# A change to a kernel

A Trainium2 kernel in Tile for eight cores. Each change is traced through the code before it is run; then its result is given, and at the end why.

## The inputs

From the reference program:

~~~python
D_MODEL = 1024
BATCH = 1
SEQ = 256
DEPTH = 1
DEC_BATCH = 1
DEC_SEQ = 256
PAST_LEN = 128
N_MOD = 6
D_SGU = D_MODEL
CHUNK = 128
SGU_HEADS = D_SGU // 128
SGU_HEAD_DIM = D_SGU // SGU_HEADS
D_POOL = D_MODEL
POOL_WINDOWS = (2, 4, 8, 16)
POOL_GROUPS = len(POOL_WINDOWS)
POOL_GROUP_DIM = D_POOL // POOL_GROUPS
N_BRANCH = 2
D_IN = 2 * D_SGU + D_POOL + N_BRANCH * D_MODEL
N_GROUPS = 4
EXPERTS_PER_GROUP = 8
N_EXPERTS = N_GROUPS * EXPERTS_PER_GROUP
TOP_K = 2
D_EXPERT = D_MODEL // 2
EXPERT_BLOCK = 128
ALPHA = (2.0 * DEPTH) ** 0.25
BETA = (8.0 * DEPTH) ** -0.25
LN_EPS = 1e-5
kernel_name = "hybrid_sgu_pool_hmoe_encoder"
_drawn_inputs = setup_float32
def setup_float32(seed: int = 0) -> dict:
    key = jax.random.key(0)
    ks = jax.random.split(key, 32)
    def nrm(k, shape, scale):
        return jax.random.normal(k, shape, jnp.float32) * scale
    L, D = DEPTH, D_MODEL
    return {
        "x_prompt": nrm(ks[0], (BATCH, SEQ, D), 1.0),
        "x_sample": nrm(ks[1], (DEC_BATCH, DEC_SEQ, D), 1.0),
        "c_prompt": nrm(ks[2], (BATCH, D), 1.0),
        "c_sample": nrm(ks[3], (DEC_BATCH, D), 1.0),
        "w_mod": nrm(ks[4], (L, D, N_MOD * D), 0.5 * D ** -0.5),
        "b_mod": nrm(ks[5], (L, N_MOD * D), 0.01),
        "w_in": nrm(ks[6], (L, D, D_IN), D ** -0.5),
        "b_in": nrm(ks[7], (L, D_IN), 0.01),
        "w_spatial": nrm(ks[8], (L, SGU_HEADS, CHUNK, CHUNK), CHUNK ** -0.5),
        "b_spatial": 1.0 + nrm(ks[9], (L, SGU_HEADS, CHUNK), 0.1),
        "sgu_g": 1.0 + nrm(ks[10], (L, D_SGU), 0.05),
        "sgu_b": nrm(ks[11], (L, D_SGU), 0.01),
        "w_pool": nrm(ks[12], (L, POOL_GROUPS, POOL_GROUP_DIM, POOL_GROUP_DIM), POOL_GROUP_DIM ** -0.5),
        "pool_scale": 1.0 + nrm(ks[13], (L, D_POOL), 0.05),
        "w_branch_a": nrm(ks[14], (L, D_SGU, D), D_SGU ** -0.5),
        "w_branch_b": nrm(ks[15], (L, D_POOL, D), D_POOL ** -0.5),
        "w_out": nrm(ks[16], (L, D, D), BETA * D ** -0.5),
        "ln1_g": 1.0 + nrm(ks[17], (L, D), 0.05),
        "ln1_b": nrm(ks[18], (L, D), 0.01),
        "w_router_group": nrm(ks[19], (L, D, N_GROUPS), D ** -0.5),
        "b_router_group": nrm(ks[20], (L, N_GROUPS), 0.01),
        "w_router_expert": nrm(ks[21], (L, D, N_EXPERTS), D ** -0.5),
        "b_router_expert": nrm(ks[22], (L, N_EXPERTS), 0.01),
        "w_exp_gate": nrm(ks[23], (L, N_EXPERTS, D, D_EXPERT), D ** -0.5),
        "w_exp_up": nrm(ks[24], (L, N_EXPERTS, D, D_EXPERT), D ** -0.5),
        "w_exp_down": nrm(ks[25], (L, N_EXPERTS, D_EXPERT, D), BETA * D_EXPERT ** -0.5),
        "ln2_g": 1.0 + nrm(ks[26], (L, D), 0.05),
        "ln2_b": nrm(ks[27], (L, D), 0.01),
    }
def setup_float32(seed=0):
    import zlib
    import numpy as np
    out = dict(_drawn_inputs(seed))
    spreads = {}
    factors = {'b_mod': 8.0,
     'b_in': 8.0,
     'b_spatial': 8.0,
     'sgu_g': 22.994,
     'sgu_b': 64.0,
     'pool_scale': 8.0,
     'ln1_b': 5.219,
     'b_router_group': 57.491,
     'b_router_expert': 51.264,
     'ln2_b': 6.241}
    for name, (base, spread) in spreads.items():
        noise = np.random.default_rng([zlib.crc32(name.encode()), seed]).standard_normal(out[name].shape)
        drawn = base * np.exp(spread * noise) if base else spread * noise
        out[name] = __import__('jax').numpy.asarray(drawn.astype(out[name].dtype))
    for name, factor in factors.items():
        out[name] = (out[name] * factor).astype(out[name].dtype)
    return out
def setup_inputs():
    return {k: jnp.asarray(v).astype(jnp.bfloat16) for k, v in setup_float32(0).items()}
~~~

## The kernel

This version passes the check below. Parts that the changes do not touch are left out, as marked.

~~~python
import numpy as np
import ml_dtypes
import concourse.bass as bass
from concourse import mybir
BF = mybir.dt.bfloat16
F32 = mybir.dt.float32
U32 = mybir.dt.uint32
ALU = mybir.AluOpType
ACT = mybir.ActivationFunctionType
AX = mybir.AxisListType
GROUPS = [list(range(8))]
ALL = ("core_a", "core_b", "hbm")
ALPHA = 2.0 ** 0.25
EPS = 1e-5
CAP = 128
SLOTS = 4 * CAP
def input_shard_spec():
    return {
# ... lines 19 to 22 left out
        "w_mod": (None, ALL, None),
        "w_spatial": (None, ALL, None, None),
        "b_spatial": (None, ALL, None),
# ... lines 26 to 30 left out
def _consts():
    p = np.arange(128)
    ident = np.eye(128, dtype=np.float32)
    pair = 0.5 * (p[:, None] % 64 == p[None, :] % 64)
    tri = (p[:, None] < 64) & (p[:, None] < (p[None, :] % 64))
    onesh = np.repeat((p[:, None] < 64), 128, axis=1)
    c1 = np.concatenate([ident, pair, tri, onesh], axis=1).astype(ml_dtypes.bfloat16)
# ... lines 38 to 43 left out
            mt[gi, t, t] -= 1.0
    mt = mt.reshape(4, 2, 128, 256).transpose(0, 2, 1, 3).astype(ml_dtypes.bfloat16)
    return c1, np.ascontiguousarray(mt)
def kernel(tc, ins, outs):
    nc = tc.nc
    PE, DVE, AC, POOL, SP = nc.tensor, nc.vector, nc.scalar, nc.gpsimd, nc.sync
    pid = nc.partition_id()
    c1_np, mt_np = _consts()
    c1_d = nc.inline_tensor(c1_np, "const_c1")
    mt_d = nc.inline_tensor(mt_np, "const_mt")
# ... lines 54 to 97 stand in the diff
        wpl = T([128, 4, 2, 256], BF, "wpl")
        wbb = T([128, 8, 128], BF, "wbb")
        wba = T([128, 8, 128], BF, "wba")
        wout = T([128, 8, 1024], BF, "wout")
        lnp = T([128, 4, 512], BF, "lnp")
        wrg = T([128, 2, 16], BF, "wrg")
        wre = T([128, 2, 128], BF, "wre")
# ... lines 105 to 204 stand in the diff
        dall = T([128, 8, 512], BF, "dall")
        aall = T([128, 8, 512], BF, "aall")
        mrec = T([128, 8, 64], BF, "mrec")
# ... lines 208 to 263 stand in the diff
        vmv = T([128, 4, 2], F32, "vmv")
# ... lines 265 to 277 stand in the diff
                PE.matmul(pd[:, s * 256 : (s + 1) * 256], zp[:, 2 * s + a], mt[:, a], start=(a == 0), stop=(a == 1))
# ... lines 279 to 311 stand in the diff
        DVE.tensor_copy(out=wsT[:], in_=pws[:, 0:128])
        vr = vrec[:].rearrange("p r (t c) -> p r t c", c=2)
        mu = T([128, 4], F32, "mu")
        DVE.tensor_reduce(out=mu[:], in_=vr[:, :, :, 0].rearrange("p r t -> p t r"), axis=AX.X, op=ALU.add)
        DVE.tensor_scalar(out=mu[:], in0=mu[:], scalar1=0.125, scalar2=None, op0=ALU.mult)
        dmu = T([128, 8, 4], F32, "dmu")
        DVE.tensor_tensor(out=dmu[:], in0=vr[:, :, :, 0], in1=mu[:].unsqueeze(1).broadcast_to([128, 8, 4]), op=ALU.subtract)
        DVE.tensor_tensor(out=dmu[:], in0=dmu[:], in1=dmu[:], op=ALU.mult)
        DVE.tensor_tensor(out=dmu[:], in0=dmu[:], in1=vr[:, :, :, 1], op=ALU.add)
        rs = T([128, 4], F32, "rs")
        DVE.tensor_reduce(out=rs[:], in_=dmu[:].rearrange("p r t -> p t r"), axis=AX.X, op=ALU.add)
        DVE.tensor_scalar(out=rs[:], in0=rs[:], scalar1=0.125, scalar2=EPS, op0=ALU.mult, op1=ALU.add)
        POOL.tensor_tensor(out=rs[:], in0=rs[:], in1=mhalf[:], op=ALU.pow)
        vln = T([128, 4, 128], BF, "vln")
        for t in range(4):
# ... lines 327 to 332 stand in the diff
            PE.matmul(pmx[:, t * 128 : (t + 1) * 128], ones1[:], rv[:, 256:384], start=False, stop=True)
# ... lines 334 to 367 stand in the diff
                PE.matmul(pt[h * 64 : (h + 1) * 64, :], mrec[:, k], wout[:, k, h * 512 : (h + 1) * 512], start=(k == 0), stop=(k == 7),
                          tile_position=(0, 64 * h))
        wlast = T([128, 2, 4096], BF, "wlast")
        wu.append(wlast[:, 0].rearrange("p (h j f) -> p h j f", h=2, j=4))
        wd.append(wlast[:, 1].rearrange("p (c f) -> p c f", c=4))
        load_gu(wu[3], "w_exp_up", 3)
        load_dn(wd[3], 3)
        h2all = T([128, 8, 512], BF, "h2all")
        grec = T([128, 8, 32], F32, "grec")
        frec = T([128, 8, 512], BF, "frec")
        orec = T([128, 8, 512], BF, "orec")
        es2 = contextlib.ExitStack()
        cc = es2.enter_context(
            tc.collective(replica_groups=GROUPS, shared_outs=[t[:] for t in (h2all, grec, frec, orec)], sems=4, stream="c2"))
        r1 = T([128, 512], F32, "r1")
        DVE.tensor_tensor(out=r1[:], in0=pt[:], in1=modb[:, 0], op=ALU.mult)
        DVE.scalar_tensor_tensor(out=r1[:], in0=xt[:], scalar=ALPHA, in1=r1[:], op0=ALU.mult, op1=ALU.add)
        mean1, rstd1 = pair_stats(r1[:], "l1")
        x1 = T([128, 512], F32, "x1")
        DVE.scalar_tensor_tensor(out=x1[:], in0=r1[:], scalar=mean1, in1=lnp[:, 0], op0=ALU.subtract, op1=ALU.mult)
        DVE.scalar_tensor_tensor(out=x1[:], in0=x1[:], scalar=rstd1, in1=lnp[:, 1], op0=ALU.mult, op1=ALU.add)
# ... lines 389 to 403 stand in the diff
            PE.transpose(pht[:, j * 128 : (j + 1) * 128], hv[:, j], identf[:])
        h2T = T([128, 4, 2, 2, 64], F32, "h2T")
        phv = pht[:].rearrange("p (j h t) -> p j h t", j=4, h=2)
# ... lines 407 to 419 stand in the diff
        gix = T([128, 8], U32, "gix")
        DVE.max_index(out=gix[:], in_max=gm8[:], in_values=lgp[:])
        gixf = T([128, 1], F32, "gixf")
        DVE.tensor_copy(out=gixf[:], in_=gix[:, 0:1])
        gmask = T([128, 4], F32, "gmask")
        DVE.tensor_scalar(out=gmask[:], in0=iota8[:, 0:4], scalar1=gixf[:], scalar2=None, op0=ALU.is_equal)
        ngm = T([128, 1], F32, "ngm")
        DVE.tensor_scalar(out=ngm[:], in0=gm8[:, 0:1], scalar1=-1.0, scalar2=None, op0=ALU.mult)
        eg = T([128, 4], F32, "eg")
        gsum = T([128, 1], F32, "gsum")
        AC.activation(eg[:], L[:, 0:4], ACT.Exp, bias=ngm[:], accum_out=gsum[:])
        les = T([128, 4, 8], F32, "les")
        DVE.tensor_tensor(out=les[:], in0=L[:, 4:36].rearrange("p (g e) -> p g e", g=4), in1=gmask[:].unsqueeze(2).broadcast_to([128, 4, 8]), op=ALU.mult)
        lsel = T([128, 8], F32, "lsel")
        DVE.tensor_reduce(out=lsel[:], in_=les[:].rearrange("p g e -> p e g"), axis=AX.X, op=ALU.add)
        t8 = T([128, 8], F32, "t8")
        DVE.max(out=t8[:], in_=lsel[:])
        tix = T([128, 8], U32, "tix")
        DVE.max_index(out=tix[:], in_max=t8[:], in_values=lsel[:])
        tixf = T([128, 2], F32, "tixf")
        DVE.tensor_copy(out=tixf[:], in_=tix[:, 0:2])
        dlt = T([128, 1], F32, "dlt")
        DVE.tensor_tensor(out=dlt[:], in0=t8[:, 1:2], in1=t8[:, 0:1], op=ALU.subtract)
        e1 = T([128, 1], F32, "e1")
        AC.activation(e1[:], dlt[:], ACT.Exp)
        den = T([128, 1], F32, "den")
        DVE.scalar_tensor_tensor(out=den[:], in0=e1[:], scalar=1.0, in1=gsum[:], op0=ALU.add, op1=ALU.mult)
        w01 = T([128, 2], F32, "w01")
        DVE.reciprocal(out=w01[:, 0:1], in_=den[:])
        DVE.tensor_tensor(out=w01[:, 1:2], in0=w01[:, 0:1], in1=e1[:], op=ALU.mult)
        g8a = T([128, 8], F32, "g8a")
        DVE.tensor_scalar(out=g8a[:], in0=iota8, scalar1=tixf[:, 0:1], scalar2=w01[:, 0:1], op0=ALU.is_equal, op1=ALU.mult)
        g8b = T([128, 8], F32, "g8b")
        DVE.tensor_scalar(out=g8b[:], in0=iota8, scalar1=tixf[:, 1:2], scalar2=w01[:, 1:2], op0=ALU.is_equal, op1=ALU.mult)
        DVE.tensor_tensor(out=g8a[:], in0=g8a[:], in1=g8b[:], op=ALU.add)
# ... lines 455 to 462 stand in the diff
        DVE.tensor_scalar(out=msk[:], in0=mine[:], scalar1=0.0, scalar2=None, op0=ALU.is_gt)
# ... lines 464 to 477 stand in the diff
        slot = T([128, 8], F32, "slot")
        DVE.tensor_reduce(out=slot[:], in_=sl[:], axis=AX.X, op=ALU.add)
        DVE.tensor_scalar(out=slot[:], in0=slot[:], scalar1=-1.0, scalar2=None, op0=ALU.add)
        wtok = T([128, 8], F32, "wtok")
        DVE.tensor_reduce(out=wtok[:], in_=mine[:], axis=AX.X, op=ALU.add)
        oh = T([128, 8, SLOTS], BF, "oh")
        for r in range(8):
            DVE.tensor_scalar(out=oh[:, r], in0=iota_s[:], scalar1=slot[:, r : r + 1], scalar2=None, op0=ALU.is_equal)
        h2v = h2all[:].rearrange("p r (m j) -> p r j m", j=4)
        xg = T([128, 8, SLOTS], BF, "xg")
        for j in range(4):
            pg = [PS("pg0"), PS("pg1")]
            for r in range(8):
                for h in range(2):
# ... lines 492 to 518 stand in the diff
            sg = sb.tile([128, 4 * CAP], BF, name="sg", bufs=2)
            AC.activation(sg[:], pgt[:, 0 : 4 * CAP], ACT.Silu)
            hid = sb.tile([128, 4, CAP], BF, name="hid", bufs=2)
            DVE.tensor_tensor(out=hid[:].rearrange("p f c -> p (f c)"), in0=sg[:], in1=put[:, 0 : 4 * CAP], op=ALU.mult)
            hids[e] = hid
        def down(e):
            for n in range(2):
                py = PS("py")
                for f in range(4):
                    PE.matmul(py[0:CAP, :], hids[e][:, f], wd[e][:, f, n * 512 : (n + 1) * 512], start=(f == 0), stop=(f == 3))
                if n == 0:
                    DVE.tensor_copy(out=y[:, e, 0:512], in_=py[0:CAP, :])
# ... lines 531 to 536 stand in the diff
        down(3)
        fs = T([128, 8, 512], BF, "fs")
        for s in range(8):
            pf = PS("pf")
            for e in range(4):
                for h in range(2):
                    PE.matmul(pf[h * 64 : (h + 1) * 64, :], stm[:, e, s * 64 : (s + 1) * 64], y[:, e, h * 512 : (h + 1) * 512], start=(e == 0), stop=(e == 3),
                              tile_position=(0, 64 * h))
            if s % 2 == 0:
                DVE.tensor_copy(out=fs[:, s], in_=pf[:])
            else:
                AC.copy(fs[:, s], pf[:])
        alltoall(cc, 2, frec[:], fs[:])
        pF = PS("pF")
        for r in range(8):
            PE.matmul(pF[:], ident, frec[:, r], start=(r == 0), stop=(r == 7))
        r2 = T([128, 512], F32, "r2")
        DVE.tensor_tensor(out=r2[:], in0=pF[:], in1=modb[:, 3], op=ALU.mult)
        DVE.scalar_tensor_tensor(out=r2[:], in0=x1[:], scalar=ALPHA, in1=r2[:], op0=ALU.mult, op1=ALU.add)
        mean3, rstd3 = pair_stats(r2[:], "l3")
        DVE.scalar_tensor_tensor(out=r2[:], in0=r2[:], scalar=mean3, in1=lnp[:, 2], op0=ALU.subtract, op1=ALU.mult)
        o = T([128, 512], BF, "o")
        DVE.scalar_tensor_tensor(out=o[:], in0=r2[:], scalar=rstd3, in1=lnp[:, 3], op0=ALU.mult, op1=ALU.add)
        allgather(cc, 3, orec[:], o[:])
        es2.close()
        for s in range(2):
            for h in range(2):
                eng = SP if h == 0 else AC
                eng.dma_start(out=outs[s][0].rearrange("(r t) d -> t r d", t=32)[:, :, h * 512 : (h + 1) * 512],
                              in_=orec[h * 64 + s * 32 : h * 64 + s * 32 + 32])
~~~

## The check

Each version is built for the chip and then run in the instruction-level simulator with its race detector on. The run must end, and the outputs must be finite and agree with the reference within bounds. A version can fail by a data race, a semaphore race, a deadlock, NaN or inf, wrong values, a read of memory that it has not written, or a refusal by the build. The simulator fills memory that was never written with NaN and refuses most reads of bytes that still belong to an earlier tile. Tile gives a tile its slot at its first write; tiles of one tag take their slots in the order in which the code first writes them, while other ready work may be reordered; a deadlock over slots is found when the kernel is built.

## Change 1, to the kernel above

~~~diff
--- before.py
+++ after.py
@@ -54,44 +54,49 @@
     import contextlib
     es = contextlib.ExitStack()
     with es:
+        es.enter_context(tc.manual_schedule(engines={
+            mybir.EngineType.PE, mybir.EngineType.DVE, mybir.EngineType.Activation, mybir.EngineType.Pool, mybir.EngineType.SP}))
         sb = es.enter_context(tc.tile_pool(name="sb", bufs=1))
         psp = es.enter_context(tc.tile_pool(name="ps", bufs=1, space=bass.MemoryType.PSUM))
         SHARE = dict(
-            xrec="A", orec="A", hT="B", frec="B", dall="C", xg="C", fs="C", aall="D", oh="D",
-            wmod="WM", h2all="WM", win="W2", swt="W2", y="W2", wout="WO", wlast="WO",
-            wpl="P1", mod2r="P1", wpT="P2", stm="P2", h2T="P1",
-            tA="R", r1="R", r2="R", tB="R2", h2f="R2", wbb="R3", wba="R4", x1="R4", iota_s="R3", aT="S4",
-            wpb="R5", wrow="R5", xn="S1", h2b="S1", xnT="S2", o="S2", dT="S3", mg="S3", zp="S4",
-            gv="S5", vln="S6",
+            xrec="A", frec="A", dall="C", xg="C", fs="C", aall="D", oh="D",
+            wmod="WM", h2all="WM", win="W2", orec="W2", wout="WO", wlast="WO",
+            wpl="P1", h2T="P1", wpT="P2", stm="P2", tA="R", r1="R", r2="R", tB="R2", h2f="R2",
+            wbb="R3", iota_s="R3", wba="R4", x1="R4", wpb="R5", wrow="R5", xn="S1", h2b="S1",
+            dT="S3", mg="S3", zp="S4", aT="S4", xs="S2", o="S2",
         )
         def T(shape, dt=F32, name=None):
             return sb.tile(list(shape), dt, name=name, tag=SHARE.get(name, name))
         def PS(name, dt=F32, shape=None, tag="ps", bufs=8):
             return psp.tile(shape or ([128, 512] if dt == F32 else [128, 1024]), dt, name=name, tag=tag, bufs=bufs)
+        F16 = mybir.dt.float16
         cT = T([128, 2], BF, "cT")
+        xt = T([128, 512], BF, "xt")
+        c1 = T([128, 512], BF, "c1")
+        wmod = T([128, 6144], BF, "wmod")
+        AC.dma_start(out=c1[:], in_=c1_d[:, :])
         SP.dma_start(out=cT[:, 0:1], in_=ins["c_prompt"].rearrange("o p -> p o"))
         SP.dma_start(out=cT[:, 1:2], in_=ins["c_sample"].rearrange("o p -> p o"))
-        xt = T([128, 512], BF, "xt")
         for h in range(2):
             for s, nm in enumerate(("x_prompt", "x_sample")):
-                AC.dma_start(out=xt[h * 64 + s * 32 : h * 64 + s * 32 + 32, :], in_=ins[nm][0, :, h * 512 : (h + 1) * 512])
-        c1 = T([128, 512], BF, "c1")
-        AC.dma_start(out=c1[:], in_=c1_d[:, :])
-        wmod = T([128, 6144], BF, "wmod")
-        for i in range(3):
-            cut = (0, 704, 1408, 2048)
-            SP.dma_start(out=wmod[:, cut[i] : cut[i + 1]], in_=ins["w_mod"][0, :, cut[i] : cut[i + 1]])
+                (AC if h == 0 else SP).dma_start(out=xt[h * 64 + s * 32 : h * 64 + s * 32 + 32, :], in_=ins[nm][0, :, h * 512 : (h + 1) * 512])
+        for i in range(2):
+            SP.dma_start(out=wmod[:, 1024 * i : 1024 * i + 1024], in_=ins["w_mod"][0, :, 1024 * i : 1024 * i + 1024])
+        win = T([128, 5, 8, 128], BF, "win")
+        winv = ins["w_in"][0].rearrange("(k p) (m c) -> m p k c", p=128, m=5)
+        def load_win(m, n=4):
+            w = 8 // n
+            return [SP.dma_start(out=win[:, m, w * i : w * i + w], in_=winv[m][:, w * i : w * i + w, bass.ds(pid * 128, 128)]) for i in range(n)]
+        load_win(1, 2)
+        load_win(2, 2)
         rows = T([64, 128], BF, "rows")
         SP.dma_start(out=rows[0:48, :], in_=ins["b_mod"][0].rearrange("(a b) -> a b", b=128))
         SP.dma_start(out=rows[48:53, :], in_=ins["b_in"][0].rearrange("(m c) -> m c", m=5)[:, bass.ds(pid * 128, 128)])
         SP.dma_start(out=rows[53:61, :], in_=ins["pool_scale"][0].rearrange("(a b) -> a b", b=128))
-        win = T([128, 5, 8, 128], BF, "win")
-        winv = ins["w_in"][0].rearrange("(k p) (m c) -> m p k c", p=128, m=5)
-        def load_win(m):
-            return [SP.dma_start(out=win[:, m, 2 * i : 2 * i + 2], in_=winv[m][:, 2 * i : 2 * i + 2, bass.ds(pid * 128, 128)]) for i in range(4)]
-        load_win(1)
-        load_win(2)
         rv = T([1, 384], BF, "rv")
+        SP.dma_start(out=rv[:, 256:384], in_=ins["b_spatial"][0])
+        SP.dma_start(out=rv[:, 0:128], in_=ins["b_in"][0:1, bass.ds(1024 + pid * 128, 128)])
+        SP.dma_start(out=rv[:, 128:256], in_=ins["b_in"][0:1, bass.ds(2048 + pid * 128, 128)])
         wsp = T([128, 128], BF, "wsp")
         sgb = T([128, 2, 128], BF, "sgb")
         mt = T([128, 2, 256], BF, "mt")
@@ -105,100 +110,51 @@
         rbr = T([1, 36], BF, "rbr")
         wg, wu, wd = [], [], []
         for e in range(4):
-            wg.append(T([128, 2, 4, 512], BF, f"wg{e}"))
+            wg.append(T([128, 2, 4, 512], BF, f"wg{e}")[:])
             if e < 3:
-                wu.append(T([128, 2, 4, 512], BF, f"wu{e}"))
-                wd.append(T([128, 4, 1024], BF, f"wd{e}"))
+                wu.append(T([128, 2, 4, 512], BF, f"wu{e}")[:])
+                wd.append(T([128, 4, 1024], BF, f"wd{e}")[:])
         def later_loads_1():
-            SP.dma_start(out=rv[:, 256:384], in_=ins["b_spatial"][0])
-            SP.dma_start(out=rv[:, 0:128], in_=ins["b_in"][0:1, bass.ds(1024 + pid * 128, 128)])
-            SP.dma_start(out=rv[:, 128:256], in_=ins["b_in"][0:1, bass.ds(2048 + pid * 128, 128)])
-            r = []
-            for m in (0, 3, 4):
-                r += load_win(m)
+            r = load_win(0) + load_win(3) + load_win(4)
             SP.dma_start(out=mt[:], in_=mt_d[bass.ds(pid // 2, 1)].rearrange("g p a t -> p (g a) t"))
             SP.dma_start(out=wsp[:], in_=ins["w_spatial"][0, 0])
             SP.dma_start(out=sgb[:, 0], in_=ins["sgu_g"][0:1, :].broadcast_to([128, 128]))
             SP.dma_start(out=sgb[:, 1], in_=ins["sgu_b"][0:1, :].broadcast_to([128, 128]))
+            for i in range(8):
+                SP.dma_start(out=wmod[:, 2048 + 512 * i : 2560 + 512 * i], in_=ins["w_mod"][0, :, 2048 + 512 * i : 2560 + 512 * i])
             for g in range(4):
                 SP.dma_start(out=wpl[:, g], in_=ins["w_pool"][0, g].rearrange("(a p) c -> p a c", p=128))
             for w_, nm in ((wbb, "w_branch_b"), (wba, "w_branch_a")):
                 for i in range(4):
                     SP.dma_start(out=w_[:, 2 * i : 2 * i + 2], in_=ins[nm][0].rearrange("(k p) c -> p k c", p=128)[:, 2 * i : 2 * i + 2])
-            cut = [2048 + 683 * i for i in range(6)] + [6144]
-            for i in range(6):
-                SP.dma_start(out=wmod[:, cut[i] : cut[i + 1]], in_=ins["w_mod"][0, :, cut[i] : cut[i + 1]])
+            for k in range(8):
+                for c in range(2):
+                    SP.dma_start(out=wout[:, k, c * 512 : c * 512 + 512], in_=ins["w_out"][0, k * 128 : (k + 1) * 128, c * 512 : c * 512 + 512])
             for i, nm in enumerate(("ln1_g", "ln1_b", "ln2_g", "ln2_b")):
                 for h in range(2):
                     SP.dma_start(out=lnp[h * 64 : (h + 1) * 64, i], in_=ins[nm][0:1, h * 512 : (h + 1) * 512].broadcast_to([64, 512]))
-            wov = ins["w_out"][0].rearrange("(k p) c -> p k c", p=128)
-            for k in range(0, 8, 2):
-                for c in ((0, 352), (352, 704), (704, 1024)):
-                    SP.dma_start(out=wout[:, k : k + 2, c[0] : c[1]], in_=wov[:, k : k + 2, c[0] : c[1]])
             SP.dma_start(out=wrg[:], in_=ins["w_router_group"][0].rearrange("(h p j) c -> p h (j c)", p=128, j=4))
             SP.dma_start(out=wre[:], in_=ins["w_router_expert"][0].rearrange("(h p j) c -> p h (j c)", p=128, j=4))
             SP.dma_start(out=rbr[:, 0:4], in_=ins["b_router_group"][0:1, :])
             SP.dma_start(out=rbr[:, 4:36], in_=ins["b_router_expert"][0:1, :])
             for e in range(4):
-                load_gu(wg[e][:], "w_exp_gate", e)
+                load_gu(wg[e], "w_exp_gate", e)
                 if e < 3:
-                    load_gu(wu[e][:], "w_exp_up", e)
-                    load_dn(wd[e][:], e)
+                    load_gu(wu[e], "w_exp_up", e)
+                    load_dn(wd[e], e)
             return r
         def load_gu(t_, nm, e):
             v = ins[nm][0][bass.ds(pid + 8 * e, 1)].rearrange("e (h p j) f -> p (e h) (j f)", p=128, j=4)
             tv = t_.rearrange("p h j f -> p h (j f)")
             for h in range(2):
-                for a, b in ((0, 704), (704, 1376), (1376, 2048)):
-                    SP.dma_start(out=tv[:, h, a:b], in_=v[:, h, a:b])
+                for a in range(0, 2048, 512):
+                    SP.dma_start(out=tv[:, h, a : a + 512], in_=v[:, h, a : a + 512])
         def load_dn(t_, e):
             v = ins["w_exp_down"][0][bass.ds(pid + 8 * e, 1)].rearrange("e (p c) f -> p (e c f)", c=4)
             tv = t_.rearrange("p c f -> p (c f)")
-            cut = (0, 704, 1376, 2048, 2752, 3424, 4096)
-            for i in range(6):
-                SP.dma_start(out=tv[:, cut[i] : cut[i + 1]], in_=v[:, cut[i] : cut[i + 1]])
-        ident = c1[:, 0:128]
-        tri = c1[:, 256:384]
-        onesh = c1[:, 384:512]
-        identf = T([128, 128], F32, "identf")
-        pairf = T([128, 128], F32, "pairf")
-        DVE.tensor_copy(out=identf[:], in_=ident)
-        DVE.tensor_copy(out=pairf[:], in_=c1[:, 128:256])
-        ones1 = T([1, 128], BF, "ones1")
-        DVE.memset(ones1[:], 1.0)
-        ones1f = T([1, 128], F32, "ones1f")
-        DVE.memset(ones1f[:], 1.0)
-        iota_p = T([128, 4], F32, "iota_p")
-        POOL.iota(iota_p[:], pattern=[[CAP, 4]], base=0, channel_multiplier=1, allow_small_or_imprecise_dtypes=True)
-        iota8t = T([128, 8], F32, "iota8t")
-        POOL.iota(iota8t[:], pattern=[[1, 8]], base=0, channel_multiplier=0, allow_small_or_imprecise_dtypes=True)
-        iota8 = iota8t[:]
-        mhalf = T([128, 4], F32, "mhalf")
-        DVE.memset(mhalf[:], -0.5)
-        def pair_stats(src, nm):
-            st = T([128, 6], F32, nm + "_st")
-            DVE.bn_stats(out=st[:], in_=src)
-            mv = T([128, 2], F32, nm + "_mv")
-            DVE.bn_aggr(out=mv[:], in_=st[:])
-            pm = PS(nm + "_pm")
-            PE.matmul(pm[:, 0:2], pairf[:], mv[:], start=True, stop=True)
-            mean = T([128, 2], F32, nm + "_mean")
-            DVE.tensor_copy(out=mean[:], in_=pm[:, 0:2])
-            dm = T([128, 1], F32, nm + "_dm")
-            DVE.tensor_tensor(out=dm[:], in0=mv[:, 0:1], in1=mean[:, 0:1], op=ALU.subtract)
-            var = T([128, 1], F32, nm + "_var")
-            DVE.scalar_tensor_tensor(out=var[:], in0=dm[:], scalar=dm[:], in1=mean[:, 1:2], op0=ALU.mult, op1=ALU.add)
-            rstd = T([128, 1], F32, nm + "_rstd")
-            DVE.tensor_scalar(out=var[:], in0=var[:], scalar1=EPS, scalar2=None, op0=ALU.add)
-            POOL.tensor_tensor(out=rstd[:], in0=var[:], in1=mhalf[:, 0:1], op=ALU.pow)
-            return mean[:, 0:1], rstd[:]
-        def allgather(cc, i, dst, src):
-            inc = cc.remote_dma_broadcast_einops(dst, src, remote_sem=cc.sems[i], repeat="R p f -> S p R f")
-            cc.wait_inc(cc.sems[i], inc, acquire=[dst])
-        def alltoall(cc, i, dst, src):
-            inc = cc.remote_dma_broadcast_einops(dst, src, remote_sem=cc.sems[i], rearrange="R p S f -> S p R f")
-            cc.wait_inc(cc.sems[i], inc, acquire=[dst])
-        xrec = T([128, 8, 512], BF, "xrec")
+            for a in range(0, 4096, 512):
+                SP.dma_start(out=tv[:, a : a + 512], in_=v[:, a : a + 512])
+        xrec = T([128, 2, 8, 8, 32], BF, "xrec")
         mod1_rec = T([128, 8, 32], F32, "mod1_rec")
         mod2_rec = T([128, 8, 64], F32, "mod2_rec")
         vrec = T([128, 8, 8], F32, "vrec")
@@ -208,56 +164,104 @@
         recs = [xrec, mod1_rec, mod2_rec, vrec, dall, aall, mrec]
         es1 = contextlib.ExitStack()
         cc = es1.enter_context(
-            tc.collective(replica_groups=GROUPS, shared_outs=[t[:] for t in recs], sems=len(recs), stream="c1"))
-        X_X, X_M1, X_M2, X_V, X_D, X_A, X_MG = range(7)
+            tc.collective(replica_groups=GROUPS, shared_outs=[t[:] for t in recs], sems=len(recs) + 1, stream="c1"))
+        X_X, X_M1, X_M2, X_V, X_D, X_A, X_MG, X_X2 = range(8)
+        def allgather(cc, i, dst, src):
+            inc = cc.remote_dma_broadcast_einops(dst, src, remote_sem=cc.sems[i], repeat="R p f -> S p R f")
+            cc.wait_inc(cc.sems[i], inc, acquire=[dst])
+        def alltoall(cc, i, dst, src):
+            inc = cc.remote_dma_broadcast_einops(dst, src, remote_sem=cc.sems[i], rearrange="R p S f -> S p R f")
+            cc.wait_inc(cc.sems[i], inc, acquire=[dst])
+        ident = c1[:, 0:128]
+        tri = c1[:, 256:384]
+        onesh = c1[:, 384:512]
+        identf = T([128, 128], F32, "identf")
+        pairf = T([128, 128], F32, "pairf")
+        ident16 = T([64, 64], F16, "ident16")
+        ones1 = T([1, 128], BF, "ones1")
+        DVE.memset(ones1[:], 1.0)
+        ones1f = T([1, 128], F32, "ones1f")
+        DVE.memset(ones1f[:], 1.0)
+        epsr = T([1, 2], F32, "epsr")
+        DVE.memset(epsr[:, 0:1], 0.0)
+        DVE.memset(epsr[:, 1:2], EPS)
+        mhalf = T([128, 4], F32, "mhalf")
+        DVE.memset(mhalf[:], -0.5)
+        z32 = T([128, 32], BF, "z32")
+        DVE.memset(z32[:], 0.0)
+        lgp = T([128, 8], F32, "lgp")
+        DVE.memset(lgp[:, 4:8], -3.0e38)
+        iota_p = T([128, 4], F32, "iota_p")
+        POOL.iota(iota_p[:], pattern=[[CAP, 4]], base=0, channel_multiplier=1, allow_small_or_imprecise_dtypes=True)
+        iota8t = T([128, 8], F32, "iota8t")
+        POOL.iota(iota8t[:], pattern=[[1, 8]], base=0, channel_multiplier=0, allow_small_or_imprecise_dtypes=True)
+        iota8 = iota8t[:]
+        iota_e = T([128, 4], F32, "iota_e")
+        POOL.iota(iota_e[:], pattern=[[CAP, 4]], base=1, channel_multiplier=0, allow_small_or_imprecise_dtypes=True)
+        iota_s = T([128, SLOTS], F16, "iota_sx")
+        POOL.iota(iota_s[:], pattern=[[1, SLOTS]], base=0, channel_multiplier=0, allow_small_or_imprecise_dtypes=True)
+        def pair_stats(src, nm):
+            pm = PS(nm + "_pm")
+            PE.matmul(pm[:, 0:2], ones1f[:], epsr[:], start=True, stop=False)
+            st = T([128, 6], F32, nm + "_st")
+            DVE.bn_stats(out=st[:], in_=src)
+            mv = T([128, 2], F32, nm + "_mv")
+            DVE.bn_aggr(out=mv[:], in_=st[:])
+            PE.matmul(pm[:, 0:2], pairf[:], mv[:], start=False, stop=True)
+            mean = T([128, 2], F32, nm + "_mean")
+            DVE.tensor_copy(out=mean[:], in_=pm[:, 0:2])
+            dm = T([128, 1], F32, nm + "_dm")
+            DVE.tensor_tensor(out=dm[:], in0=mv[:, 0:1], in1=mean[:, 0:1], op=ALU.subtract)
+            var = T([128, 1], F32, nm + "_var")
+            DVE.scalar_tensor_tensor(out=var[:], in0=dm[:], scalar=dm[:], in1=mean[:, 1:2], op0=ALU.mult, op1=ALU.add)
+            rstd = T([128, 1], F32, nm + "_rstd")
+            POOL.tensor_tensor(out=rstd[:], in0=var[:], in1=mhalf[:, 0:1], op=ALU.pow)
+            return mean[:, 0:1], rstd[:]
         th = T([128, 2], F32, "th")
         AC.activation(th[:], cT[:], ACT.Tanh, scale=0.5)
         sc_f = T([128, 2], F32, "sc_f")
+        silc = T([128, 2], BF, "silc")
         DVE.scalar_tensor_tensor(out=sc_f[:], in0=th[:], scalar=1.0, in1=cT[:], op0=ALU.add, op1=ALU.mult)
-        silc = T([128, 2], BF, "silc")
         DVE.tensor_scalar(out=silc[:], in0=sc_f[:], scalar1=0.5, scalar2=None, op0=ALU.mult)
-        pcol = PS("pcol", BF)
-        PE.transpose(pcol[:, 0:61], rows[0:61, :], c1[0:61, 0:61])
-        col = T([128, 61], F32, "col")
-        DVE.tensor_copy(out=col[:], in_=pcol[:, 0:61])
-        def mod_part(m0, n, nm):
-            pm = PS(nm + "_ps")
-            for m in range(n):
-                PE.matmul(pm[:, 2 * m : 2 * m + 2], wmod[:, (m0 + m) * 128 : (m0 + m + 1) * 128], silc[:], start=True, stop=True)
-            part = T([128, 2 * n], F32, nm + "_part")
-            last = DVE.tensor_copy(out=part[:], in_=pm[:, 0 : 2 * n])
-            if m0 == 0:
-                for d in later_loads_1():
-                    tc.add_manual_dep(d.ins, last.ins.name, mybir.DependencyInfo(mybir.DependencyClass.Sync, mybir.DependencyReason.DATA), reason="order")
-            rec = mod1_rec if m0 == 0 else mod2_rec
-            allgather(cc, X_M1 if m0 == 0 else X_M2, rec[:], part[:])
-            tot = T([128, n, 2], F32, nm + "_tot")
-            DVE.tensor_reduce(out=tot[:].rearrange("p a b -> p (a b)"), in_=rec[:].rearrange("p r c -> p c r"), axis=AX.X, op=ALU.add)
-            DVE.tensor_tensor(out=tot[:], in0=tot[:], in1=col[:, m0 : m0 + n].unsqueeze(2).broadcast_to([128, n, 2]), op=ALU.add)
-            return tot
+        DVE.tensor_copy(out=pairf[:], in_=c1[:, 128:256])
+        pm1 = PS("mod1_ps")
+        for m in range(16):
+            PE.matmul(pm1[:, 2 * m : 2 * m + 2], wmod[:, m * 128 : (m + 1) * 128], silc[:], start=True, stop=True)
         mean0, rstd0 = pair_stats(xt[:], "l0")
         xn = T([128, 512], BF, "xn")
         DVE.tensor_scalar(out=xn[:], in0=xt[:], scalar1=mean0, scalar2=rstd0, op0=ALU.subtract, op1=ALU.mult)
+        part1 = T([128, 32], F32, "part1")
+        AC.copy(part1[:], pm1[:, 0:32])
+        allgather(cc, X_M1, mod1_rec[:], part1[:])
+        pcol = PS("pcol", BF)
+        PE.transpose(pcol[:, 0:61], rows[0:61, :], c1[0:61, 0:61])
         pxt = PS("pxt", BF)
         for j in range(4):
             PE.transpose(pxt[:, j * 128 : (j + 1) * 128], xn[:, j * 128 : (j + 1) * 128], ident)
-        xnT = T([128, 512], BF, "xnT")
-        DVE.tensor_copy(out=xnT[:], in_=pxt[:, 0:512])
-        mod1 = mod_part(0, 16, "mod1")
-        allgather(cc, X_X, xrec[:], xnT[:])
-        DVE.tensor_scalar(out=mod1[:, 8:16], in0=mod1[:, 8:16], scalar1=1.0, scalar2=None, op0=ALU.add)
-        hT = T([128, 8, 2, 8, 32], BF, "hT")
-        xr = xrec[:].rearrange("p r (j h s t) -> p r j h s t", j=4, h=2, s=2)
+        xnT = T([128, 2, 8, 32], BF, "xnT")
+        DVE.tensor_copy(out=xnT[:].rearrange("p s c t -> p c s t"), in_=pxt[:, 0:512].rearrange("p (c s t) -> p c s t", c=8, s=2))
+        col = T([128, 61], F32, "col")
+        AC.copy(col[:], pcol[:, 0:61])
+        bcol = T([128, 2], F32, "bcol")
+        AC.mul(bcol[:], col[:, 51:53], 0.5)
+        DVE.tensor_copy(out=identf[:], in_=ident)
+        DVE.tensor_copy(out=ident16[:], in_=c1[0:64, 0:64])
+        mod1f = T([128, 16, 2], F32, "mod1f")
+        DVE.tensor_reduce(out=mod1f[:].rearrange("p a b -> p (a b)"), in_=mod1_rec[:].rearrange("p r c -> p c r"), axis=AX.X, op=ALU.add)
+        mod1 = T([128, 2, 2, 8], BF, "mod1")
+        for i in range(2):
+            for h in range(2):
+                DVE.tensor_tensor(out=mod1[:, i].rearrange("p s (j h) -> p h j s", h=2)[:, h], in0=mod1f[:, i * 8 + 4 * h : i * 8 + 4 * h + 4],
+                                  in1=col[:, i * 8 + 4 * h : i * 8 + 4 * h + 4].unsqueeze(2).broadcast_to([128, 4, 2]), op=ALU.add)
+        xs = T([128, 2, 8, 32], BF, "xs")
         for s in range(2):
-            for k in range(8):
-                src, sc_, sh_ = xr[:, :, k % 4, k // 4, s, :], mod1[:, 8 + k, s : s + 1], mod1[:, k, s : s + 1]
-                if k % 2 == 0:
-                    DVE.tensor_scalar(out=hT[:, k, s], in0=src, scalar1=sc_, scalar2=sh_, op0=ALU.mult, op1=ALU.add)
-                elif k == 7:
-                    POOL.tensor_scalar(out=hT[:, k, s], in0=src, scalar1=sc_, scalar2=sh_, op0=ALU.mult, op1=ALU.add)
-                else:
-                    AC.activation(hT[:, k, s], src, ACT.Identity, scale=sc_, bias=sh_)
-        hTf = hT[:].rearrange("p k s r t -> p k (s r t)")
+            scv = mod1[:, 1, s].unsqueeze(2).broadcast_to([128, 8, 32])
+            shv = mod1[:, 0, s].unsqueeze(2).broadcast_to([128, 8, 32])
+            DVE.scalar_tensor_tensor(out=xs[:, s], in0=scv, scalar=1.0, in1=xnT[:, s], op0=ALU.add, op1=ALU.mult)
+            last = DVE.tensor_tensor(out=xs[:, s], in0=xs[:, s], in1=shv, op=ALU.add)
+            allgather(cc, X_X if s == 0 else X_X2, xrec[:, s].rearrange("p r c t -> p r (c t)"), xs[:, s].rearrange("p c t -> p (c t)"))
+        for d in later_loads_1():
+            tc.add_manual_dep(d.ins, last.ins.name, mybir.DependencyInfo(mybir.DependencyClass.Sync, mybir.DependencyReason.DATA), reason="order")
         gv = T([128, 4, 128], BF, "gv")
         zp = T([128, 4, 128], BF, "zp")
         vst = T([128, 4, 6], F32, "vst")
@@ -265,13 +269,25 @@
         for t in range(4):
             ps = PS("pvp")
             for k in range(8):
-                PE.matmul(ps[:, 0:256], hTf[:, k, t * 128 : (t + 1) * 128], win[:, 1:3, k, :], start=(k == 0), stop=False)
+                PE.matmul(ps[:, 0:256], xrec[:, t // 2, 4 * (t % 2) : 4 * (t % 2) + 4, 2 * (k % 4) + k // 4, :], win[:, 1:3, k, :], start=(k == 0), stop=False)
             PE.matmul(ps[:, 0:256], ones1[:], rv[:, 0:256], start=False, stop=True)
             AC.activation(gv[:, t], ps[:, 0:128], ACT.Gelu_apprx_tanh)
             DVE.tensor_copy(out=zp[:, t], in_=ps[:, 128:256])
             DVE.bn_stats(out=vst[:, t], in_=gv[:, t])
             DVE.bn_aggr(out=vmv[:, t], in_=vst[:, t])
         allgather(cc, X_V, vrec[:], vmv[:].rearrange("p t c -> p (t c)"))
+        uT = T([128, 512], BF, "uT")
+        gt = T([128, 2, 512], BF, "gt")
+        def proj(m):
+            ps = PS("pug")
+            for s in range(2):
+                for k in range(8):
+                    PE.matmul(ps[:, s * 256 : (s + 1) * 256], win[:, m, k], xrec[:, s, :, 2 * (k % 4) + k // 4, :], start=(k == 0), stop=(k == 7))
+            if m == 0:
+                AC.activation(uT[:], ps[:], ACT.Gelu_apprx_tanh, bias=col[:, 48:49])
+            else:
+                AC.activation(gt[:, m - 3], ps[:], ACT.Tanh, bias=bcol[:, m - 3 : m - 2], scale=0.5)
+        proj(0)
         pd = PS("pd")
         for s in range(2):
             for a in range(2):
@@ -279,33 +295,6 @@
         dT = T([128, 512], BF, "dT")
         DVE.tensor_copy(out=dT[:], in_=pd[:])
         allgather(cc, X_D, dall[:], dT[:])
-        uT = T([128, 512], BF, "uT")
-        gt = T([128, 2, 512], BF, "gt")
-        bcol = T([128, 2], F32, "bcol")
-        DVE.tensor_scalar(out=bcol[:], in0=col[:, 51:53], scalar1=0.5, scalar2=None, op0=ALU.mult)
-        for m in (0, 3, 4):
-            ps = PS("pug")
-            for k in range(8):
-                PE.matmul(ps[:], win[:, m, k], hTf[:, k], start=(k == 0), stop=(k == 7))
-            if m == 0:
-                AC.activation(uT[:], ps[:], ACT.Gelu_apprx_tanh, bias=col[:, 48:49])
-            else:
-                AC.activation(gt[:, m - 3], ps[:], ACT.Tanh, bias=bcol[:, m - 3 : m - 2], scale=0.5)
-        wpT = T([128, 4, 2, 256], BF, "wpT")
-        for g in range(4):
-            pw = PS("pw", BF)
-            for b in range(2):
-                for a in range(2):
-                    PE.transpose(pw[:, b * 256 + a * 128 : b * 256 + (a + 1) * 128], wpl[:, g, a, b * 128 : (b + 1) * 128], ident)
-            for b in range(2):
-                DVE.tensor_scalar(out=wpT[:, g, b], in0=pw[:, b * 256 : (b + 1) * 256], scalar1=col[:, 53 + 2 * g + b : 54 + 2 * g + b], scalar2=None, op0=ALU.mult)
-        wpb = T([128, 8, 128], BF, "wpb")
-        for g in range(4):
-            pw = PS("pw2")
-            for a in range(2):
-                for b in range(2):
-                    PE.matmul(pw[:, a * 128 : (a + 1) * 128], wpT[:, g, b, a * 128 : (a + 1) * 128], wbb[:, 2 * g + b], start=(b == 0), stop=(b == 1))
-            AC.copy(wpb[:, 2 * g : 2 * g + 2].rearrange("p a c -> p (a c)"), pw[:, 0:256])
         pws = PS("pws", BF)
         PE.transpose(pws[:, 0:128], wsp[:], ident)
         wsT = T([128, 128], BF, "wsT")
@@ -327,6 +316,7 @@
             DVE.tensor_scalar(out=vln[:, t], in0=gv[:, t], scalar1=mu[:, t : t + 1], scalar2=rs[:, t : t + 1], op0=ALU.subtract, op1=ALU.mult)
         DVE.tensor_tensor(out=vln[:], in0=vln[:], in1=sgb[:, 0].unsqueeze(1).broadcast_to([128, 4, 128]), op=ALU.mult)
         DVE.tensor_tensor(out=vln[:], in0=vln[:], in1=sgb[:, 1].unsqueeze(1).broadcast_to([128, 4, 128]), op=ALU.add)
+        proj(3)
         pmx = PS("pmx")
         for t in range(4):
             PE.matmul(pmx[:, t * 128 : (t + 1) * 128], vln[:, t], wsT[:], start=True, stop=False)
@@ -334,34 +324,63 @@
         aT = T([128, 512], BF, "aT")
         DVE.tensor_tensor(out=aT[:], in0=pmx[:], in1=uT[:], op=ALU.mult)
         allgather(cc, X_A, aall[:], aT[:])
-        mod2 = mod_part(16, 32, "mod2")
-        DVE.tensor_scalar(out=mod2[:, 16:24], in0=mod2[:, 16:24], scalar1=1.0, scalar2=None, op0=ALU.add)
-        DVE.tensor_scalar(out=mod2[:, 0:8], in0=mod2[:, 0:8], scalar1=0.5, scalar2=None, op0=ALU.mult)
-        mod2r = T([128, 32, 2, 32], BF, "mod2r")
-        POOL.tensor_copy(out=mod2r[:], in_=mod2[:].unsqueeze(3).broadcast_to([128, 32, 2, 32]))
+        pm2 = PS("mod2_ps")
+        for m in range(32):
+            PE.matmul(pm2[:, 2 * m : 2 * m + 2], wmod[:, (16 + m) * 128 : (17 + m) * 128], silc[:], start=True, stop=True)
+        part2 = T([128, 64], F32, "part2")
+        DVE.tensor_copy(out=part2[:], in_=pm2[:, 0:64])
+        allgather(cc, X_M2, mod2_rec[:], part2[:])
+        proj(4)
+        wpT = T([128, 4, 2, 256], BF, "wpT")
+        wpb = T([128, 8, 128], BF, "wpb")
+        for g in range(4):
+            pw = PS("pw", BF)
+            for b in range(2):
+                for a in range(2):
+                    PE.transpose(pw[:, b * 256 + a * 128 : b * 256 + (a + 1) * 128], wpl[:, g, a, b * 128 : (b + 1) * 128], ident)
+            DVE.tensor_scalar(out=wpT[:, g, 0], in0=pw[:, 0:256], scalar1=col[:, 53 + 2 * g : 54 + 2 * g], scalar2=None, op0=ALU.mult)
+            AC.activation(wpT[:, g, 1], pw[:, 256:512], ACT.Copy, scale=col[:, 54 + 2 * g : 55 + 2 * g])
+        for g in range(4):
+            pw = PS("pw2")
+            for a in range(2):
+                for b in range(2):
+                    PE.matmul(pw[:, a * 128 : (a + 1) * 128], wpT[:, g, b, a * 128 : (a + 1) * 128], wbb[:, 2 * g + b], start=(b == 0), stop=(b == 1))
+            if g % 2 == 0:
+                AC.copy(wpb[:, 2 * g : 2 * g + 2].rearrange("p a c -> p (a c)"), pw[:, 0:256])
+            else:
+                DVE.tensor_copy(out=wpb[:, 2 * g : 2 * g + 2].rearrange("p a c -> p (a c)"), in_=pw[:, 0:256])
+        pB = PS("pB")
+        for k in range(8):
+            PE.matmul(pB[:], wpb[:, k], dall[:, k], start=(k == 0), stop=(k == 7))
+        tB = T([128, 512], BF, "tB")
+        DVE.scalar_tensor_tensor(out=tB[:], in0=gt[:, 1], scalar=1.0, in1=pB[:], op0=ALU.add, op1=ALU.mult)
+        mod2f = T([128, 32, 2], F32, "mod2f")
+        DVE.tensor_reduce(out=mod2f[:].rearrange("p a b -> p (a b)"), in_=mod2_rec[:].rearrange("p r c -> p c r"), axis=AX.X, op=ALU.add)
+        DVE.tensor_tensor(out=mod2f[:], in0=mod2f[:], in1=col[:, 16:48].unsqueeze(2).broadcast_to([128, 32, 2]), op=ALU.add)
+        mod2 = T([128, 32, 2], BF, "mod2")
+        DVE.tensor_scalar(out=mod2[:, 0:8], in0=mod2f[:, 0:8], scalar1=0.5, scalar2=None, op0=ALU.mult)
+        DVE.tensor_copy(out=mod2[:, 8:32], in_=mod2f[:, 8:32])
+        DVE.tensor_scalar(out=mod2[:, 16:24], in0=mod2f[:, 16:24], scalar1=1.0, scalar2=None, op0=ALU.add)
         modb = T([128, 4, 512], BF, "modb")
-        for i in range(4):
+        def bc_mod(i):
             pb = PS("pmb")
             for j in range(4):
                 for h in range(2):
-                    PE.matmul(pb[h * 64 : (h + 1) * 64, j * 128 : (j + 1) * 128], mod2r[:, i * 8 + h * 4 + j].rearrange("p s t -> p (s t)"), ident, start=True, stop=True,
-                              tile_position=(0, 64 * h))
+                    PE.matmul(pb[h * 64 : (h + 1) * 64, j * 128 : (j + 1) * 128], mod2[:, i * 8 + h * 4 + j].unsqueeze(2).broadcast_to([128, 2, 32]), ident,
+                              start=True, stop=True, tile_position=(0, 64 * h))
             AC.copy(modb[:, i], pb[:])
-        pB = PS("pB")
-        for k in range(8):
-            PE.matmul(pB[:], wpb[:, k], dall[:, k], start=(k == 0), stop=(k == 7))
-        tB = T([128, 512], F32, "tB")
-        DVE.scalar_tensor_tensor(out=tB[:], in0=gt[:, 1], scalar=1.0, in1=pB[:], op0=ALU.add, op1=ALU.mult)
         pA = PS("pA")
         for k in range(8):
             PE.matmul(pA[:], wba[:, k], aall[:, k], start=(k == 0), stop=(k == 7))
-        tA = T([128, 512], F32, "tA")
+        tA = T([128, 512], BF, "tA")
         DVE.scalar_tensor_tensor(out=tA[:], in0=gt[:, 0], scalar=1.0, in1=pA[:], op0=ALU.add, op1=ALU.mult)
         mg = T([128, 8, 2, 32], BF, "mg")
         DVE.tensor_tensor(out=mg[:].rearrange("p r s t -> p s r t"), in0=tA[:].rearrange("p (s r t) -> p s r t", s=2, r=8),
                           in1=tB[:].rearrange("p (s r t) -> p s r t", s=2, r=8), op=ALU.add)
         alltoall(cc, X_MG, mrec[:], mg[:].rearrange("p r s t -> p r (s t)"))
         es1.close()
+        for i in range(4):
+            bc_mod(i)
         pt = PS("pt")
         for k in range(8):
             for h in range(2):
@@ -389,15 +408,15 @@
         mean2, rstd2 = pair_stats(x1[:], "l2")
         h2f = T([128, 512], F32, "h2f")
         DVE.scalar_tensor_tensor(out=h2f[:], in0=x1[:], scalar=mean2, in1=modb[:, 2], op0=ALU.subtract, op1=ALU.mult)
+        wr = T([128, 8, 36], F32, "wr")
+        AC.copy(wr[:, :, 0:4], wrg[:].rearrange("p h (j c) -> p (h j) c", j=4))
+        AC.copy(wr[:, :, 4:36], wre[:].rearrange("p h (j c) -> p (h j) c", j=4))
+        rbrf = T([1, 36], F32, "rbrf")
+        AC.copy(rbrf[:], rbr[:])
         DVE.scalar_tensor_tensor(out=h2f[:], in0=h2f[:], scalar=rstd2, in1=modb[:, 1], op0=ALU.mult, op1=ALU.add)
         h2b = T([128, 512], BF, "h2b")
         AC.copy(h2b[:], h2f[:])
         allgather(cc, 0, h2all[:], h2b[:])
-        wr = T([128, 8, 36], F32, "wr")
-        POOL.tensor_copy(out=wr[:, :, 0:4], in_=wrg[:].rearrange("p h (j c) -> p (h j) c", j=4))
-        POOL.tensor_copy(out=wr[:, :, 4:36], in_=wre[:].rearrange("p h (j c) -> p (h j) c", j=4))
-        rbrf = T([1, 36], F32, "rbrf")
-        POOL.tensor_copy(out=rbrf[:], in_=rbr[:])
         pht = PS("pht")
         hv = h2f[:].rearrange("p (m j) -> p j m", j=4)
         for j in range(4):
@@ -407,13 +426,11 @@
         DVE.tensor_copy(out=h2T[:, :, :, 0], in_=phv)
         AC.copy(h2T[:, :, :, 1], phv)
         pl = PS("pl")
+        PE.matmul(pl[:, 0:36], ones1f[:], rbrf[:], start=True, stop=False)
         for k in range(8):
-            PE.matmul(pl[:, 0:36], h2T[:, k % 4, k // 4].rearrange("p d t -> p (d t)"), wr[:, k], start=(k == 0), stop=False)
-        PE.matmul(pl[:, 0:36], ones1f[:], rbrf[:], start=False, stop=True)
+            PE.matmul(pl[:, 0:36], h2T[:, k % 4, k // 4].rearrange("p d t -> p (d t)"), wr[:, k], start=False, stop=(k == 7))
         L = T([128, 36], F32, "L")
         DVE.tensor_copy(out=L[:], in_=pl[:, 0:36])
-        lgp = T([128, 8], F32, "lgp")
-        DVE.memset(lgp[:, 4:8], -3.0e38)
         DVE.tensor_copy(out=lgp[:, 0:4], in_=pl[:, 0:4])
         gm8 = T([128, 8], F32, "gm8")
         DVE.max(out=gm8[:], in_=lgp[:])
@@ -455,8 +472,6 @@
         G = T([128, 4, 8], F32, "G")
         DVE.tensor_tensor(out=G[:], in0=gmask[:].unsqueeze(2).broadcast_to([128, 4, 8]), in1=g8a[:].unsqueeze(1).broadcast_to([128, 4, 8]), op=ALU.mult)
         allgather(cc, 1, grec[:], G[:].rearrange("p g e -> p (g e)"))
-        iota_s = T([128, SLOTS], F32, "iota_s")
-        POOL.iota(iota_s[:], pattern=[[1, SLOTS]], base=0, channel_multiplier=0, allow_small_or_imprecise_dtypes=True)
         mine = T([128, 8, 4], F32, "mine")
         DVE.tensor_copy(out=mine[:], in_=grec[:].rearrange("p r (g e) -> p r g e", g=4)[:, :, :, bass.ds(pid, 1)].rearrange("p r g e -> p r (g e)"))
         msk = T([128, 8, 4], F32, "msk")
@@ -464,14 +479,10 @@
         mskb = T([128, 8, 4], BF, "mskb")
         DVE.tensor_copy(out=mskb[:], in_=msk[:])
         pp = PS("pp")
-        z32 = T([128, 32], BF, "z32")
-        POOL.memset(z32[:], 0.0)
         PE.matmul(pp[:, 0:32], onesh, z32[:], start=True, stop=False)
         for r in range(7):
             PE.matmul(pp[:, 4 * (r + 1) : 32], onesh, mskb[:, r].unsqueeze(1).broadcast_to([128, 7 - r, 4]), start=False, stop=False)
         PE.matmul(pp[:, 0:32], tri, mskb[:].rearrange("p r e -> p (r e)"), start=False, stop=True)
-        iota_e = T([128, 4], F32, "iota_e")
-        POOL.iota(iota_e[:], pattern=[[CAP, 4]], base=1, channel_multiplier=0, allow_small_or_imprecise_dtypes=True)
         sl = T([128, 8, 4], F32, "sl")
         DVE.tensor_tensor(out=sl[:], in0=pp[:, 0:32].rearrange("p (r e) -> p r e", e=4), in1=iota_e[:].unsqueeze(1).broadcast_to([128, 8, 4]), op=ALU.add)
         DVE.tensor_tensor(out=sl[:], in0=sl[:], in1=msk[:], op=ALU.mult)
@@ -492,27 +503,30 @@
                     PE.matmul(pg[h][:], h2v[h * 64 : (h + 1) * 64, r, j], oh[h * 64 : (h + 1) * 64, r], start=(r == 0), stop=(r == 7))
             DVE.tensor_copy(out=xg[:, j], in_=pg[0][:])
             AC.copy(xg[:, 4 + j], pg[1][:])
-        swt = T([128, 2, 8, 128], F32, "swt")
-        slb, wtb = swt[:, 0], swt[:, 1]
-        POOL.tensor_copy(out=slb, in_=slot[:].unsqueeze(2).broadcast_to([128, 8, 128]))
-        POOL.tensor_copy(out=wtb, in_=wtok[:].unsqueeze(2).broadcast_to([128, 8, 128]))
-        psl = PS("psl")
-        pwt = PS("pwt")
-        for r in range(8):
-            PE.matmul(psl[:, r * 64 : (r + 1) * 64], slb[0:64, r], identf[0:64, 0:64], start=True, stop=True)
-        for r in range(8):
-            PE.matmul(pwt[:, r * 64 : (r + 1) * 64], wtb[0:64, r], identf[0:64, 0:64], start=True, stop=True)
-        wrow = T([128, 512], F32, "wrow")
-        AC.copy(wrow[:], pwt[:])
+        slot16 = T([128, 8], F16, "slot16")
+        DVE.tensor_copy(out=slot16[:], in_=slot[:])
+        whl = T([128, 2, 8], BF, "whl")
+        DVE.tensor_copy(out=whl[:, 0], in_=wtok[:])
+        DVE.tensor_tensor(out=whl[:, 1], in0=wtok[:], in1=whl[:, 0], op=ALU.subtract)
         stm = T([128, 4, 512], BF, "stm")
-        for e in range(4):
-            DVE.scalar_tensor_tensor(out=stm[:, e], in0=psl[:], scalar=iota_p[:, e : e + 1], in1=wrow[:], op0=ALU.is_equal, op1=ALU.mult)
+        def scatter_mat():
+            psl = PS("psl")
+            pwt = PS("pwt")
+            for r in range(8):
+                PE.matmul(psl[:, r * 64 : (r + 1) * 64], slot16[0:64, r : r + 1].broadcast_to([64, 128]), ident16[:], start=True, stop=True)
+            for r in range(8):
+                for i in range(2):
+                    PE.matmul(pwt[:, r * 64 : (r + 1) * 64], whl[0:64, i, r : r + 1].broadcast_to([64, 128]), c1[0:64, 0:64], start=(i == 0), stop=(i == 1))
+            wrow = T([128, 512], F32, "wrow")
+            AC.copy(wrow[:], pwt[:])
+            for e in range(4):
+                DVE.scalar_tensor_tensor(out=stm[:, e], in0=psl[:], scalar=iota_p[:, e : e + 1], in1=wrow[:], op0=ALU.is_equal, op1=ALU.mult)
         y = T([128, 4, 1024], BF, "y")
         hids = {}
         def gate_up(e):
             pgt, put = PS("pgt"), PS("put")
             for (p_, w_) in ((pgt, wg[e]), (put, wu[e])):
-                wv = w_[:].rearrange("p h j (m c) -> p h j c m", c=4) if e < 3 or p_ is pgt else w_.rearrange("p h j (m c) -> p h j c m", c=4)
+                wv = w_.rearrange("p h j (m c) -> p h j c m", c=4)
                 for f in range(4):
                     for k in range(8):
                         PE.matmul(p_[:, f * CAP : (f + 1) * CAP], wv[:, k // 4, k % 4, f], xg[:, k, e * CAP : (e + 1) * CAP], start=(k == 0), stop=(k == 7))
@@ -531,6 +545,7 @@
                 else:
                     AC.copy(y[:, e, 512:1024], py[0:CAP, :])
         gate_up(0)
+        scatter_mat()
         for e in range(1, 4):
             gate_up(e)
             down(e - 1)
~~~

### Trace

1. The hunks, in order.
 - `tc.manual_schedule` on five engines.
 - SHARE loses `hT`, `swt`, `y`, `mod2r`, `xnT`, `gv` and `vln`, puts `orec` on W2, `frec` on A and adds `xs`.
 - Loads recut: `wmod`, `win`, `wout`, experts.
 - `xrec` is [128,2,8,8,32], with semaphore X_X2.
 - Constants move up, `iota_s` (tile name "iota_sx") among them; `epsr` and `ident16` are new.
 - `pair_stats` seeds EPS by matmul.
 - Modulation is applied before the gather.
 - `proj`, the pool weights and mod2 move.
 - The router bias goes first, `swt` is replaced by `slot16` and `whl`, and `scatter_mat` is added.

2. Does `manual_schedule` make a slot cycle? With engines in written order, a tile waits for the reads and writes of the earlier tile on its slot. `wlast` (WO) follows the `pt` matmuls that read `wout`. `h2all` (WM) follows `pm2`, and `orec` (W2) and `frec` (A) follow `proj(4)`. `stm` follows the `pw2` matmuls on `wpT`, and `h2T` follows the transposes of `wpl`. Each reader is printed before the new owner's write, so no cycle shows. PSUM has eight "ps" slots, and each `PS` tile's readers come within a few tiles.

3. Are the new loads complete? `wmod` takes 0:1024 and 1024:2048, then 2048+512·i for i=0..7, the last ending at 6144. `load_win(1, 2)` has w=4 and covers 0:4 and 4:8; `load_win(0)` has w=2. `wout` gets k=0..7 in two halves. `load_gu` covers 0, 512, 1024, 1536; `load_dn` ends at 3584+512=4096. All bytes are written.

4. Is the channel order preserved? `pxt` columns are j·128+h·64+s·32+t, which as (c s t) gives c=2j+h. The projection reads `2 * (k % 4) + k // 4`: k=0 gives 0, k=5 gives 3 (j=1, h=1), k=7 gives 7. `mod1` with `"p s (j h) -> p h j s"` receives rows i·8+4h+j at c=2j+h. Shift is i=0 and scale is i=1, and `scalar=1.0` adds the one. For t=3, `xrec[:, 1, 4:8]` is 128 tokens of s=1. The order matches.

5. Does one semaphore serve two gathers? `sems=len(recs) + 1` gives 8; the range names 0..7, and s=0 uses X_X, s=1 uses X_X2. Each wait has its own semaphore.

6. Is `pair_stats` right? `PE.matmul(pm[:, 0:2], ones1f[:], epsr[:], start=True, stop=False)` writes [0, EPS] on 128 partitions; the `pairf` matmul covers the same columns and adds. Column 1 becomes mean variance + EPS, so `var` needs no later add. The Trainium skill's PSUM page says a first matmul with the flag clears and overwrites, and later ones add, which is this sequence. `epsr`, `ones1f` and `pairf` are written earlier. The router bias does the same over 36 columns; `stop` falls at k=7.

7. Are the scatter operands legal and exact? Slots −1..511 are exact in fp16, and `ident16` is fp16, so both matmul operands match. `whl` holds a bf16 high part and a remainder, summed by i=0,1. `iota_s` in fp16 holds 0..511 exactly. POOL writes only SBUF. `rbrf`, `wr` and `lgp[:, 4:8]` are written before they are read.

8. Does SBUF still hold everything? The old kernel had hT/frec on B and y inside W2. The new one drops B (8192) and gives `y` its own 8192. `xnT` (1024) leaves S2, which `xs`/`o` still fill, and "iota_sx" adds 1024 outside R3. So the growth is over 2 KiB, and the total needs forming, in bytes per partition:
 - A, C, D: 24576; WM 12288; W2 10240; WO 16384; P1, P2: 8192; R to R5: 10240; S1 to S4: 4096; `gv`, `vln` 2048. Subtotal 88064.
 - Ten expert tiles: 81920, to 169984. `y` 8192, `lnp` 4096, `modb` 4096, `xnT` 1024, `uT` and `gt` 3072: 190464.
 - `mod1_rec` 1024, `mod2_rec` 2048, `vrec` 256, `mrec` 1024, `grec` 1024: 195840.
 - `xt`, `c1` 2048; `identf`, `pairf`, `ones1`, `ones1f` 1792; `sg`, `hid` twice each 4096; iota_sx 1024: 204800.
 - `wr` 1152, `wre` 512, `wrg` 64; `mt` 1024, `sgb` 512, `wsp`, `wsT`, `rows` 768, `rv` 768: 209600.

9. The remaining tiles. `col`, `mod1f`, `mod1`, `mod2f`, `mod2`, `part1`, `part2`, `ident16`, `z32`, `dmu`, `L`, `G`, `mine`, `msk`, `mskb`, `les`, `sl`, `rbr`, `rbrf`, `vst`, `vmv` come to about 2716 bytes. Thirty-four scalar-sized tiles plus four `pair_stats` sets (52 bytes each) come to about 800. The unpadded sum is about 213116; with each tile rounded up to 32 bytes it is about 214240.

10. What is the limit? The Trainium skill's SBUF page gives 224 KiB active less 16 KiB of descriptor scratch, about 208 KiB, that is 212992 bytes. The sum exceeds it by about 0.1 KiB unpadded and 1.2 KiB padded. Check on the passing code: removing `xnT` 1024, iota 1024, `mod1` 64, `mod2` 128, `ident16` 128, `epsr`, `slot16`, `whl` 96 gives about 211776 padded, which fits, so the count agrees with the passing version. The limit is stated as approximate, which leaves some doubt.

11. Weighing. The logic of order, semaphores and values closes everywhere traced; the dropped tag sharing for `xnT` and `iota_s` pushes the pool past the stated space. That would be met at the build, before any run, on every schedule. The forecast is a refusal for lack of SBUF space, with a pass as the alternative if the real limit is slightly higher.

Verdict before the run: the build refuses it (chance of passing: 40 in 100).

### Result

The version was refused by the build.

~~~text
AssertionError: matmul: the stationary operand (lhsT) lowers to [[4096, 128], [256, 4], [1, 32]], which must be a [K, M] pattern with exactly one free dimension (got 3 dims including the partition dim); slice or rearrange lhsT so its free dims merge (the compiler back end: "RHS AP can only have one free dimension")
~~~

## Why change 1 failed

Another version passed the same check. Against the failing version:

~~~diff
--- before.py
+++ after.py
@@ -59,7 +59,7 @@
         sb = es.enter_context(tc.tile_pool(name="sb", bufs=1))
         psp = es.enter_context(tc.tile_pool(name="ps", bufs=1, space=bass.MemoryType.PSUM))
         SHARE = dict(
-            xrec="A", frec="A", dall="C", xg="C", fs="C", aall="D", oh="D",
+            xrec="A", frec="A", dall="C", xg="C", fs="C", aall="D", oh="D", y="D",
             wmod="WM", h2all="WM", win="W2", orec="W2", wout="WO", wlast="WO",
             wpl="P1", h2T="P1", wpT="P2", stm="P2", tA="R", r1="R", r2="R", tB="R2", h2f="R2",
             wbb="R3", iota_s="R3", wba="R4", x1="R4", wpb="R5", wrow="R5", xn="S1", h2b="S1",
@@ -269,8 +269,11 @@
         for t in range(4):
             ps = PS("pvp")
             for k in range(8):
-                PE.matmul(ps[:, 0:256], xrec[:, t // 2, 4 * (t % 2) : 4 * (t % 2) + 4, 2 * (k % 4) + k // 4, :], win[:, 1:3, k, :], start=(k == 0), stop=False)
-            PE.matmul(ps[:, 0:256], ones1[:], rv[:, 0:256], start=False, stop=True)
+                for c in range(4):
+                    PE.matmul(ps[32 * c : 32 * c + 32, 0:256], xrec[:, t // 2, 4 * (t % 2) + c, 2 * (k % 4) + k // 4, :], win[:, 1:3, k, :], start=(k == 0), stop=False,
+                              tile_position=(0, 32 * c))
+            for c in range(4):
+                PE.matmul(ps[32 * c : 32 * c + 32, 0:256], ones1[:, 0:32], rv[:, 0:256], start=False, stop=True, tile_position=(0, 32 * c))
             AC.activation(gv[:, t], ps[:, 0:128], ACT.Gelu_apprx_tanh)
             DVE.tensor_copy(out=zp[:, t], in_=ps[:, 128:256])
             DVE.bn_stats(out=vst[:, t], in_=gv[:, t])
@@ -365,9 +368,10 @@
         def bc_mod(i):
             pb = PS("pmb")
             for j in range(4):
-                for h in range(2):
-                    PE.matmul(pb[h * 64 : (h + 1) * 64, j * 128 : (j + 1) * 128], mod2[:, i * 8 + h * 4 + j].unsqueeze(2).broadcast_to([128, 2, 32]), ident,
-                              start=True, stop=True, tile_position=(0, 64 * h))
+                for c in range(4):
+                    h, q = c // 2, c % 2
+                    PE.matmul(pb[c * 32 : c * 32 + 32, j * 128 : (j + 1) * 128], mod2[:, i * 8 + h * 4 + j, q : q + 1].broadcast_to([128, 32]), ident,
+                              start=True, stop=True, tile_position=(0, 32 * c))
             AC.copy(modb[:, i], pb[:])
         pA = PS("pA")
         for k in range(8):
~~~

The refused matmul is the `pvp` projection, whose stationary operand is `xrec[:, t // 2, 4 * (t % 2) : 4 * (t % 2) + 4, 2 * (k % 4) + k // 4, :]`. `xrec` is [128, 2, 8, 8, 32]: its row is 2·8·8·32 = 4096 elements, a step of the third index is 8·32 = 256, and the last index is contiguous. The slice is therefore [[4096, 128], [256, 4], [1, 32]], the pattern in the message. The two free dims cannot merge, because 256 is not 32.

The rule, from the message, is that lhsT is a [K, M] pattern with exactly one free dimension. The moving operand is not held to it: `proj` passes `xrec[:, s, :, 2 * (k % 4) + k // 4, :]` as rhs, and the passing version keeps that line.

Before the change, `hTf` held (s r t) contiguously, so a 128-token slice was one run. `bc_mod` breaks the same rule: `mod2[...].unsqueeze(2).broadcast_to([128, 2, 32])` has steps 1 and 0, where `mod2r` had been materialised. It stands later, so it is not the operand named.

The repair issues one matmul per 32-token block c, with lhsT [128, 32], into partitions 32c to 32c+31, and does the same per q in `bc_mod`. That is a cure: each block opens and closes its own accumulation in its own 32-partition quadrant, which the Trainium skill's PSUM page gives as independent.

On a chip. The build refuses this version, so no program exists and nothing reaches a chip.

The trace in hindsight. The forecast was right, but by a wrong cause: the trace blamed SBUF space, and the message blames a stationary operand.

Step 11 is false in "a refusal for lack of SBUF space": the refusal is of lhsT with free dims [256, 4] and [1, 32].

Step 4 read the very slice and checked only its channel order, which is right; step 7 tested operand legality only for the scatter. No step tested the free dims of `xrec` or `mod2` as lhsT.

The sums of steps 8 to 10 recount: 209600, 213116, 214240 and 211776 bytes, against 212992. Whether this version overflows stays open, since the matmul was refused first; the limit itself is approximate. The passing version does not settle it: its diff also puts `y` on tag D, which takes 8192 bytes off the sum, so its being built shows only that the smaller sum fits. That line has no part in the refusal of the matmul.

To carry over. When a change feeds a matmul's stationary operand straight from a receive buffer or a broadcast view instead of a copied tile, write out its steps and counts and check that the free dims merge into one; the moving operand in this kernel is allowed more.
